# A change to a kernel

A Trainium2 kernel in raw Bass. Each change is traced through the code before it is run; then its result is given, and at the end why.

## The inputs

From the reference program:

~~~python
D_MODEL = 1024
BATCH = 1
SEQ = 256
DEPTH = 1
CHUNK = 64
D_CONV = D_MODEL
CONV_WIDTH = 31
SSM_EXPAND = 2
D_INNER = SSM_EXPAND * D_MODEL
HEAD_DIM = 64
N_SSM_HEADS = D_INNER // HEAD_DIM
D_STATE = 128
N_GROUPS = 4
SSM_CONV_WIDTH = 4
D_XBC = D_INNER + 2 * N_GROUPS * D_STATE
D_FF = ((8 * D_MODEL // 3 + 255) // 256) * 256
IN_COLS = 2 * D_CONV + D_INNER + D_XBC + N_SSM_HEADS + 2 * D_MODEL
NORM_EPS = 1e-6
LN_EPS = 1e-5
DEPTH_2 = 2
N_MIXERS = 2
A_HEADS = 8
A_DK = 128
A_DV = 128
A_CONV = 5
A_W = A_HEADS * A_DK
A_VW = A_HEADS * A_DV
A_CONV_CH = 2 * A_W + A_VW
A_IN = 2 * A_W + 2 * A_VW + 4 * A_HEADS
B_HEADS = 4
B_DK = 128
B_DV = 256
B_RANK = 16
B_TAU = 16.0
B_KW = B_HEADS * B_DK
B_VW = B_HEADS * B_DV
B_IN = 2 * B_KW + 2 * B_VW + 2 * B_RANK
D_FF_2 = 4 * D_MODEL
DEEPNORM_ALPHA = (2 * DEPTH_2) ** 0.25
DEEPNORM_BETA = (8 * DEPTH_2) ** -0.25
RMS_EPS = 1e-6
N_A_LAYERS = (DEPTH_2 + 1) // 2
N_B_LAYERS = DEPTH_2 // 2
F32 = jnp.float32
def setup_inputs(seed=0):
    out = dict(first_inputs(seed))
    for name, value in second_inputs(seed + 1).items():
        if name != "x":
            out[name + "_2"] = value
    return out
def setup_inputs(seed=0):
    import zlib
    import numpy as np
    out = dict(_drawn_inputs(seed))
    spreads = {}
    factors = {'b_ada_mix': 5.066,
     'conv_dw_b': 8.0,
     'conv_ln_w': 3.951,
     'conv_ln_b': 8.0,
     'ssm_conv_b': 8.0,
     'd_skip': 8.0,
     'ssm_norm_w': 2.867,
     'b_ada_ffn': 4.08,
     'a_norm_g_2': 8.0,
     'b_gate_b_2': 5.967,
     'b_norm_g_2': 8.0}
    for name, (base, spread) in spreads.items():
        noise = np.random.default_rng([zlib.crc32(name.encode()), seed]).standard_normal(out[name].shape)
        drawn = base * np.exp(spread * noise) if base else spread * noise
        out[name] = __import__('jax').numpy.asarray(drawn.astype(out[name].dtype))
    for name, factor in factors.items():
        out[name] = (out[name] * factor).astype(out[name].dtype)
    return out
~~~

## The kernel

This version passes the check below. Parts that the changes do not touch are left out, as marked.

~~~python
import math
from contextlib import ExitStack
import concourse.bass as bass
from concourse import mybir
F32 = mybir.dt.float32
F32R = mybir.dt.float32r
I32 = mybir.dt.int32
ALU = mybir.AluOpType
ACT = mybir.ActivationFunctionType
P = 128
T = 256
NT = T // P
D = 1024
DT = D // P
KT = 8
COLS = 256
D_INNER = 2048
NH = 32
# ... lines 19 to 33 left out
class Chain:
    def __init__(self, eng, sem):
        self.eng, self.sem, self.n, self.off = eng, sem, 0, 0
    def link(self, ins):
        self.tick(ins)
        self.wait()
    def tick(self, ins):
        ins.then_inc(self.sem, 1)
        self.n += 1
    def wait(self, back=0):
        self.eng.wait_ge(self.sem, self.n - back + self.off)
    def loop(self, j, per, times):
        self.start, self.per, self.times = self.n, per, times
        self.off = j * per
    def done(self):
        assert self.n - self.start == self.per, (self.n - self.start, self.per)
        self.n, self.off = self.start + self.per * self.times, 0
class Section:
    def __init__(self, name, src, nb, kts=(KT,), lo="vector"):
        self.name, self.src, self.nb, self.kts = name, src, nb, list(kts)
# ... lines 54 to 56 left out
def program(nc, a, out):
# ... lines 58 to 99 left out
    ADA_PLAN = {"ssm_out": (0, 1, 1, 1, 1, 0, 0, 0),
                "ffn_in": (0, 1, 0, 1, 0, 1, 0, 1) + (0,) * 14}
    ADA_FIRST = [("w_ada_mix", b) for b in range(8)]
# ... lines 103 to 109 stand in the diff
        s.pos, s.ada = [], []
        s.g0, s.w0, s.t0, s.o0 = len(order), w, t, o
        s.ahead = before is not None and before.lo == s.lo
        if before:
            before.next = s
        for b in range(s.nb):
            s.pos.append(len(order))
# ... lines 117 to 123 stand in the diff
    before.next = None
    SEC["a_out"].ahead, SEC["a_z"].next = True, None
    for s in SECS:
# ... lines 127 to 133 stand in the diff
    for a_, b_ in zip(SECS, SECS[1:]):
        assert b_.flat or not any(a_.ada[-4:])
    def place(s, b, u):
# ... lines 137 to 155 left out
    with ExitStack() as ctx:
# ... lines 157 to 162 left out
        def sem(name):
            return ctx.enter_context(nc.semaphore(name))
        raw = at("raw", 0, [P, 4, KT, COLS])
# ... lines 166 to 168 left out
        H = at("H", 72, [P, DT, T])
        HH = at("HH", 80, [P, DT, T], F32R)
        HL = at("HL", 88, [P, DT, T], F32R)
# ... lines 172 to 176 left out
        ones = maskf[:, P:2 * P]
# ... lines 178 to 188 left out
        dtt = small("dtt", 2 * NH)
        dat = small("dat", 2 * NH)
        spt = [small(f"spt{i}", 64) for i in range(4)]
# ... lines 192 to 195 left out
        UP = ar("UP", 0, [P, DT, T + CW - 1])
# ... lines 197 to 199 left out
        XBC = ar("XBC", 22, [P, 24, T])
# ... lines 201 to 211 left out
        ADAG = ar("ADAG", 54, [P, D])
# ... lines 213 to 216 left out
        ADR = [ar(f"ADR{i}", (46, 54, 38)[i], [P, 2 * D]) for i in range(ADA_RING)]
        XIN = ar("XIN", 22, [P, NT, D])
        ADA = ar("ADA", 30, [P, 2 * D])
# ... lines 220 to 226 left out
        pm = psum("pm", [P, 4, 512])
        landed = [sem(f"landed{i}") for i in range(4)]
        raw_used = sem("raw_used")
        ada_used = sem("ada_used")
# ... lines 231 to 237 stand in the diff
        ws2 = ar("ws2", 92, [P, DT, NH])
        ws3 = ar("ws3", 93, [P, DT, NH])
        masks = sem("masks")
        par_t, par_ok = sem("par_t"), sem("par_ok")
        silu_c, c_in, c_p = sem("silu_c"), sem("c_in"), sem("c_p")
        ada_part, ada_sum, mod_ok = sem("ada_part"), sem("ada_sum"), sem("mod_ok")
# ... lines 244 to 250 stand in the diff
        block = running.enter_context(nc.Block())
        rows, prow = [], {}
        def param(name, ap, n):
            prow[name] = sum(r[1] for r in rows)
            rows.append((ap, n))
# ... lines 256 to 289 left out
        def ada_src(name, b):
            w = a[name][0].rearrange("(k p) c -> p k c", p=P)
            if b < 8:
                return w[:, b, 0:2 * D]
            return w[:, 2 * (b - 8):2 * (b - 8) + 2, 2 * D:3 * D]
        @block.sync
        def _(sp):
            def slot_free(gb, w):
                if not isinstance(gb, int):
                    sp.wait_ge(raw_used, 2 * (w - 3))
                elif gb >= 4:
                    kind, n = order[gb - 4]
                    if kind == "w":
                        sp.wait_ge(raw_used, 2 * (n + 1))
                    else:
# ... lines 305 to 330 stand in the diff
                k = kt_of(s, u)
                if s.name == "ffn_in":
                    src = s.src(2 * j + u // 2, u % 2)
                elif s.chunks == 1:
                    src = s.src(b)
                else:
                    pair = 2 * j + u // 2 if s.chunks == 2 else j
                    k0 = sum(s.kts[:u % s.chunks])
                    src = s.src.rearrange("(k p) c -> p k c", p=P)[:, k0:k0 + k, ds(pair * COLS, COLS)]
                sp.dma_start(raw[:, slot, 0:k, :], src).then_inc(landed[slot], 16)
                for n in s.ada[b] if s.flat else ():
                    if n >= ADA_SIDE:
                        load_ada(n)
            def with_sides(s, b, u, j):
# ... lines 345 to 350 left out
                if w in SIDES:
                    w_, src, off, done = SIDES[w]
                    sp.dma_start(w_[:], src.rearrange("(k p) c -> p k c", p=P)[:, :, off:off + NH]).then_inc(done, 16)
            SIDES = {3: (ws1, w_in, OFF_DT, dt_in), 6: (ws2, a_in, A_BA, x_in), 8: (ws3, b_in, B_GL, x_in)}
            for n, s in enumerate(SECS):
                over_blocks(sp, s, lambda b, u, last, j, s=s: with_sides(s, b, u, j))
            sp.wait_ge(out_sem, 16 * 2)
        def landed_wait(eng, s, b, u):
            gb = place(s, b, u)
            eng.wait_ge(landed[gb % 4], 16 * (gb // 4 + 1) + (0 if s.flat else 4 * (b - u)))
        def split_hi(act, s, b, u, h):
# ... lines 362 to 366 left out
            act.activation(whi[:, (s.t0 + 2 * u + h) % 4, 0:k], raw[:, place(s, b, u) % 4, 0:k, h * P:h * P + P],
                           ACT.Copy).then_inc(hi_ready, 1)
        def split_lo(v, s, b, u, h):
# ... lines 370 to 375 left out
            v.tensor_tensor(wlo[:, slot, 0:k], raw[:, place(s, b, u) % 4, 0:k, h * P:h * P + P],
                            whi[:, slot, 0:k].bitcast(F32), ALU.subtract).then_inc(raw_used, 1)
# ... lines 378 to 496 left out
        NORM = {}
        for n, (name, mean, src) in enumerate(norm_list):
            NORM[name] = (n, mean, sum(m for _, m, _ in norm_list[:n]), src)
        HN = {"mix": 0, "ffn": 1, "final": 2, "gdn": 3, "ln1_0": 4, "ln2_0": 5, "gla": 6, "ln1_1": 7, "ln2_1": 8}
# ... lines 501 to 513 left out
        def norm_pe(pe, name):
            n, mean, nm, src = NORM[name]
# ... lines 516 to 528 left out
        def norm_act(act, name, shift, dst=None, between=None):
            n, mean, nm, src = NORM[name]
            sq = SQ[name]
            act.preload_act_table_set("natural_log_exp_and_others")
            for k in range(DT):
# ... lines 534 to 537 left out
                act.activation(sq[:, k], src[:, k], ACT.Square).then_inc(n_sq, 1)
# ... lines 539 to 542 left out
            for k in range(DT):
                act.wait_ge(n_t, 8 * n + k + 1)
                if name == "conv":
                    act.activation(H[:, k], sq[:, k], ACT.Silu, bias=shift(k)).then_inc(u_s, 1)
                    act.wait_ge(u_s, k + 1)
                    act.activation(UH[:, k], H[:, k], ACT.Copy).then_inc(u_hi, 1)
                else:
                    d_ = (HH if dst is None else dst)[:, k]
                    if shift is None:
                        act.activation(d_, sq[:, k], ACT.Copy).then_inc(n_hh, 1)
                    else:
                        act.activation(d_, sq[:, k], ACT.Identity, bias=shift(k)).then_inc(n_hh, 1)
        def inv_sqrt(act, dst, x, size, eps, done):
            act.activation(dst, x, ACT.Ln, bias=sc[:, eps:eps + 1], scale=1.0 / size).then_inc(ln_ok, 1)
            ln_count[0] += 1
            act.wait_ge(ln_ok, ln_count[0])
            act.activation(dst, dst, ACT.Exp, scale=-0.5).then_inc(done, 1)
        ln_count = [0]
        def norm_dve(v, name, scale, shift, between=None):
            n, mean, nm, src = NORM[name]
# ... lines 563 to 569 left out
            for k in range(DT):
                v.scalar_tensor_tensor(sq[:, k], src[:, k], scale(k), NR[:, 1], ALU.mult, ALU.mult).then_inc(n_t, 1)
# ... lines 572 to 575 left out
            for k in range(DT):
                if name == "conv":
                    v.wait_ge(u_hi, k + 1)
                    v.tensor_tensor(UL[:, k], H[:, k], UH[:, k].bitcast(F32), ALU.subtract).then_inc(u_lo, 1)
                    continue
                v.wait_ge(n_hh, 8 * HN[name] + k + 1)
                if shift is None:
                    v.tensor_tensor(HL[:, k], sq[:, k], HH[:, k].bitcast(F32), ALU.subtract).then_inc(n_hl, 1)
                else:
                    v.scalar_tensor_tensor(HL[:, k], sq[:, k], shift(k), HH[:, k].bitcast(F32), ALU.add, ALU.subtract)\
                     .then_inc(n_hl, 1)
        def norm_pool(pool, name, shift, dst):
            n = NORM[name][0]
            for k in range(DT):
                pool.wait_ge(n_t, 8 * n + k + 1)
                pool.tensor_scalar(dst[:, k], SQ[name][:, k], shift(k) if shift else 0.0, None, ALU.add)\
                    .then_inc(full_ok, 1)
# ... lines 593 to 629 left out
        VT2 = ar("VT2", 8, [P, NT, D])
# ... lines 631 to 638 left out
        W67 = ar("W67", 64, [P, 2, 2, 2 * P], F32R)
        SS = [ar(f"SS{u}", 68 + 2 * u, [P, NT, T]) for u in range(2)]
        W05 = ar("W05", 84, [P, 3, 2, 2 * P], F32R)
# ... lines 642 to 648 stand in the diff
        xbc_ok = sem("xbc_ok")
        xs_t, xs_ok, cb_p, cb_ok = sem("xs_t"), sem("xs_ok"), sem("cb_p"), sem("cb_ok")
        seg_p, e_ok, m_ok, y_p, y_ok = (sem(k) for k in ("seg_p", "e_ok", "m_ok", "y_p", "y_ok"))
# ... lines 652 to 655 left out
        ysq, ysum, ystd, yn, yhi, ylo = (sem(k) for k in ("ysq", "ysum", "ystd", "yn", "yhi", "ylo"))
        mg_ok = sem("mg_ok")
        hid_lo = sem("hid_lo")
# ... lines 659 to 668 stand in the diff
            "p_p", "ps_ok", "v_p", "vw_p", "xy_ok", "xz_ok", "m2_ok"))
        s1_p, vna_ok, vn1, r_p, rh_ok, s2_p, vn2, go_p, go_h, go_sq, hn_p, hr_ok, hn_t = (sem(k) for k in (
            "s1_p", "vna_ok", "vn1", "r_p", "rh_ok", "s2_p", "vn2", "go_p", "go_h", "go_sq", "hn_p", "hr_ok", "hn_t"))
# ... lines 672 to 677 left out
        cs = small("cs", 8)
        cum = small("cum", 2 * NH)
# ... lines 680 to 697 left out
        def ffn_in_pe(pe):
# ... lines 699 to 712 left out
            pe_section(pe, s, hrhs, free=free, after=rest_sums3, ready=(lambda k: pe.wait_ge(n_hh, 8 * HN["ffn"] + k + 1),
                                                                lambda k: pe.wait_ge(n_hl, 8 * HN["ffn"] + k + 1)))
        @block.gpsimd
        def _(pool):
# ... lines 717 to 720 left out
            pool.nop().then_inc(masks, 1)
# ... lines 722 to 734 left out
            pool.nop().then_inc(masks, 1)
            def lo_section(s):
                split_section(pool, split_lo, s, None)
# ... lines 738 to 743 stand in the diff
            pool.wait_ge(ylo, 16)
            for lv in range(7):
                b = 1 << lv
# ... lines 747 to 756 left out
                c.link(pool.tensor_tensor(gm[:, lv], lm[:, 0], lm[:, 1], ALU.add))
            c.link(pool.memset(on128[:], 1.0 / P))
            pool.nop().then_inc(mask2, 1)
# ... lines 760 to 777 left out
            pool.nop().then_inc(gz, 1)
# ... lines 779 to 781 left out
            def sums_to(dst, lv, d):
                b = 1 << lv
                n_ = P // (2 * b)
                c.link(pool.memset(dst.bitcast(F32), 1.0))
                left, right = (dst.rearrange("p (n t b) -> p n t b", t=2, b=b)[:, :, side] for side in range(2))
# ... lines 787 to 797 left out
                    c.link(pool.tensor_copy(W67[:, tk, d, P:], sides[d]))
            pool.nop().then_inc(w_ok, 1)
            norm_pool(pool, "ln2_0", par_col("ln2_b"), X)
# ... lines 801 to 807 stand in the diff
                if n == 4:
                    act.wait_ge(c_p, 1)
                    act.activation(cs[:], pm[:, 2, 0:DT], ACT.Silu).then_inc(silu_c, 1)
                    act.preload_act_table_set("natural_log_exp_and_others")
                act.dma_start(PRW[p0:p0 + m, i, :], ap).then_inc(par_in, 16)
            for q in range(4):
                act.wait_ge(xt_p, q + 1)
                act.activation(X[:, 2 * q:2 * q + 2], acc[:, q].rearrange("p (d t) -> p d t", d=2), ACT.Copy)\
                   .then_inc(x_ok, 1)
            def conv_b_hi():
                for h in range(2):
# ... lines 819 to 827 stand in the diff
                   .then_inc(acc_free, 1)
            split_section(act, split_hi, SEC["conv_b"], conv_b)
            def a_more(b):
                if b == 0:
                    act.preload_act_table_set("natural_log_exp_and_others")
                    act.wait_ge(dt_in, 16 * 6)
                    act.activation(dtb[:, NH:], dtb[:, NH:], ACT.Exp).then_inc(ez, 1)
                    act.activation(gab[:, 16:32], gab[:, 16:32], ACT.Exp).then_inc(ez, 1)
                elif b == 1:
                    act.wait_ge(sp_x, 1)
                    act.activation(spt[2][:], spt[1][:], ACT.Exp, scale=-1.0).then_inc(sp_e, 1)
            split_section(act, split_hi, SEC["conv_a"], None, extra=a_more)
            def conv_first(s, dst, w, bias):
                def evac(b, u, h, j):
                    tile_done(act, s, b, h)
                    act.activation(dst[:, ds(2 * b + h, 1)], acc[:, out_slot(s, u, h), 0:T], ACT.Identity,
# ... lines 844 to 846 left out
            def xbc_more(b):
                if b == 0:
                    act.wait_ge(dat_ok, 1)
                    act.activation(dtt[:], dtt[:], ACT.Ln).then_inc(lnd_ok, 1)
# ... lines 851 to 861 left out
            def xs_copy(g_, tk):
                act.wait_ge(xs_t, 2 * g_ + tk + 1)
                if g_ == 0 and tk == 0:
                    act.wait_ge(dt_p, 1)
                if g_ > 1:
                    act.wait_ge(y_p, 8 * (g_ - 1))
                act.activation(XT[:, g_ % 2, tk], pm[:, 3], ACT.Copy).then_inc(xs_ok, 1)
            def z_more(b):
# ... lines 870 to 879 left out
                if b in (3, 4):
                    for gi in (2 * b - 6, 2 * b - 5):
                        act.wait_ge(cb_p, gi + 1)
                        act.activation(CB[:, gi], pm[:, 2 + gi % 2, 0:3 * P], ACT.Copy).then_inc(cb_ok, 1)
# ... lines 884 to 893 left out
            def gate_raw(q):
                s = SEC["g"]
                tile_done(act, s, q // 2, q % 2)
                act.activation(G[:, q], acc[:, out_slot(s, q // 2 % 4, q % 2), 0:T], ACT.Copy).then_inc(acc_free, 1)
# ... lines 898 to 904 left out
            for q in range(16):
# ... lines 906 to 923 left out
                if q == 14:
                    for k in range(DT):
                        act.wait_ge(n_t, 8 * NORM["conv"][0] + k + 1)
                        act.activation(CT[:, k], CT[:, k], ACT.Silu, bias=pc("conv_ln_b", k)).then_inc(u_s, 1)
                        if k:
                            act.wait_ge(u_s, k)
                            act.activation(UH[:, k - 1], CT[:, k - 1], ACT.Copy).then_inc(u_hi, 1)
                    act.wait_ge(u_s, DT)
                    act.activation(UH[:, DT - 1], CT[:, DT - 1], ACT.Copy).then_inc(u_hi, 1)
            def conv_more(b):
# ... lines 934 to 940 left out
                elif b == 2:
                    act.wait_ge(w_used, SEC["conv_out"].t0 + 4)
                    for k in range(16):
                        if k % 4 == 0:
                            act.wait_ge(yn, k // 4 + 1)
                        act.activation(YH[:, k], XBC[:, k], ACT.Copy, scale=pc("ssm_norm_w", k)).then_inc(yhi, 1)
                    act.activation(G[:, 8:16], G[:, 8:16], ACT.Sigmoid).then_inc(sgate_ok, 1)
            split_section(act, split_hi, SEC["conv_out"], None, extra=conv_more)
            def merged_hi(b):
                if b % 2 and b > 1:
                    for i in (b - 3, b - 2):
                        act.wait_ge(mg_ok, i + 1)
                        act.activation(UH[:, i], H[:, i], ACT.Copy).then_inc(u_hi, 1)
# ... lines 954 to 1050 left out
            for g in range(2):
# ... lines 1052 to 1060 left out
                for lv in range(1, 7):
# ... lines 1062 to 1067 left out
                    for u in range(2):
                        act.wait_ge(p_p, 14 * g + 2 * lv + u + 1)
                        act.activation(PS[u][:], bank(u, 0), ACT.Copy).then_inc(ps_ok, 1)
# ... lines 1071 to 1107 left out
            for d in range(2):
                act.dma_start(gw[16 * d:16 * d + 16, d, :], a["b_gate_w2_2"][0, d]).then_inc(gw_in, 16)
                act.dma_start(gw[NH:NH + 1, d, :], a["b_gate_b_2"][0, d:d + 1]).then_inc(gw_in, 16)
# ... lines 1111 to 1125 left out
            def gate_hi(q):
                act.wait_ge(la_ok, q + 1)
                act.activation(LAH[:, q], LA[:, q], ACT.Copy).then_inc(lh_ok, 1)
            def qk_more(b):
                if b == 1:
                    act.wait_ge(gl_p, 1)
                    act.activation(glt[0:NH], pm[0:NH, 3, 0:T], ACT.Copy).then_inc(gl_ok, 1)
# ... lines 1133 to 1145 left out
            def head_copy(h):
                act.wait_ge(bo_p, h + 1)
                o_ = pm[:, 2].rearrange("p (e t) -> p e t", e=2)
                act.activation(H[:, 2 * h:2 * h + 2], o_, ACT.Copy).then_inc(hc_ok, 1)
                act.activation(SQX[:, 2 * h:2 * h + 2], o_, ACT.Square).then_inc(bo_ok, 1)
            def head_std(i):
                act.wait_ge(l2_sum, 2 * i + 2)
                inv_sqrt(act, RS[:, 2 * i:2 * i + 2], pm[:, 3].rearrange("p (e t) -> p e t", e=2), T, 0, l2_std)
            def heads_hi(i):
                act.wait_ge(hr2_ok, i + 1)
                act.activation(HH[:, 4 * i:4 * i + 4], H[:, 4 * i:4 * i + 4], ACT.Copy).then_inc(n_hh, 4)
# ... lines 1157 to 1178 left out
            for q in range(4):
                act.wait_ge(ot_p, q + 1)
                act.activation(XOUT[:, q // 2, ds((q % 2) * 512, 512)], pm[:, q], ACT.Copy).then_inc(ot_ok, 1)
# ... lines 1182 to 1185 left out
        def _(v):
            c = Chain(v, vchain)
# ... lines 1188 to 1191 left out
            def ada_step(dst, src, k, first, free):
                if first:
                    ins = v.tensor_scalar(dst, src, cs[:, k:k + 1], None, ALU.mult)
                else:
                    ins = v.scalar_tensor_tensor(dst, src, cs[:, k:k + 1], dst, ALU.mult, ALU.add)
                if free:
                    ins.then_inc(ada_used, 1)
# ... lines 1199 to 1232 stand in the diff
                    r = raw[:, gb % 4].rearrange("p k c -> p (k c)")
                if b < 8:
                    ada_step(ADA2A[:], r, b, b == 0, True)
                else:
                    dst = ADA2B[:] if name == "w_ada_mix" else ADAG[:]
                    ada_step(dst, r[:, 0:D], 2 * (b - 8), b == 8, False)
                    ada_step(dst, r[:, D:], 2 * (b - 8) + 1, False, True)
            def b_more(b):
                for n in SEC["conv_b"].ada[b]:
# ... lines 1242 to 1247 left out
            def softplus(n, x, dst):
                ax, e, s_, = spt[1][:, 0:x.shape[1]], spt[2][:, 0:x.shape[1]], spt[3][:, 0:x.shape[1]]
                if n:
                    c.link(v.scalar_tensor_tensor(ax, x, -1.0, x, ALU.mult, ALU.max))
                    v.nop().then_inc(sp_x, 1)
                v.wait_ge(sp_e, n + 1)
                c.link(v.tensor_scalar(ax, e, 2.0, None, ALU.add))
                c.link(v.reciprocal(ax, ax))
                c.link(v.tensor_tensor(e, e, ax, ALU.mult))
                c.link(v.tensor_tensor(s_, e, e, ALU.mult))
                c.link(v.tensor_scalar(ax, s_, 1.0 / 17, None, ALU.mult))
                for k in range(7, 0, -1):
                    c.link(v.scalar_tensor_tensor(ax, ax, 1.0 / (2 * k + 1), s_, ALU.add, ALU.mult))
                c.link(v.scalar_tensor_tensor(ax, ax, 1.0, e, ALU.add, ALU.mult))
                c.link(v.tensor_scalar(ax, ax, 2.0, None, ALU.mult))
                c.link(v.scalar_tensor_tensor(dst, x, 0.0, ax, ALU.max, ALU.add))
            def steps():
                v.wait_ge(dt_p, 1)
                v.wait_ge(dt_in, 16 * 6)
                for tk in range(NT):
                    c.link(v.tensor_tensor(spt[0][:, tk * NH:tk * NH + NH], pm[:, 2, tk * NH:tk * NH + NH],
                                           dtb[:, 0:NH], ALU.add))
                c.link(v.scalar_tensor_tensor(spt[1][:], spt[0][:], -1.0, spt[0][:], ALU.mult, ALU.max))
                v.nop().then_inc(sp_x, 1)
            def log_decays():
                v.wait_ge(ez, 1)
                for tk in range(NT):
                    c.link(v.scalar_tensor_tensor(dat[:, tk * NH:tk * NH + NH], dtt[:, tk * NH:tk * NH + NH], -1.0,
                                                  dtb[:, NH:], ALU.mult, ALU.mult))
                c.link(v.tensor_copy(DATH[:], dat[:]))
                c.link(v.tensor_tensor(DATL[:], dat[:], DATH[:].bitcast(F32), ALU.subtract))
                c.link(v.tensor_scalar(dtt[:], dtt[:], 1e-37, None, ALU.max))
                c.link(v.tensor_copy(dsk[0:64, NH:], dsk[0:64, 0:NH:2]))
                c.link(v.tensor_copy(dsk[64:P, NH:], dsk[64:P, 1:NH:2]))
                v.nop().then_inc(dat_ok, 1)
# ... lines 1283 to 1291 stand in the diff
            v.wait_ge(acc_free, 8 + 4)
            split_section(v, split_lo, SEC["conv_a"], conv_a, extra=a_more)
            v.wait_ge(ada_used, 8 + 8)
            v.nop().then_inc(rest_part, 1)
            TAPS = [(i, w_) for tiles in ((0, 1, 2, 3), (4, 5), (6, 7)) for w_ in range(CW) for i in tiles]
            tapped, sums, late = {}, {}, []
            def taps(n):
                for _ in range(min(n, len(TAPS))):
                    i, w_ = TAPS.pop(0)
                    src, at_ = UP[:, i, w_:w_ + T], slice(i % 2 * T, i % 2 * T + T)
# ... lines 1302 to 1331 left out
            def xbc_more(b):
                taps(2)
                if b == 3:
                    v.wait_ge(cum_p, 1)
                    v.wait_ge(lnd_ok, 1)
                    v.tensor_tensor(cum[:], dtt[:], pm[:, 2, 0:2 * NH], ALU.subtract).then_inc(bias_ok, 1)
# ... lines 1338 to 1341 left out
                    v.nop().then_inc(mod_ok, 1)
# ... lines 1343 to 1349 left out
            v.nop().then_inc(pm_free, 1)
# ... lines 1351 to 1357 left out
            def y_out(q):
                v.wait_ge(y_p, 2 * q + 2)
                yt, half = XBC[:, q], y_bank(q)
                v.scalar_tensor_tensor(half, yt, dsk[:, NH + q:NH + q + 1], half, ALU.mult, ALU.add).then_inc(y_ok, 1)
                v.wait_ge(y_ok, q + 1)
                v.tensor_tensor(yt, half, Z[:, q], ALU.mult).then_inc(yz_ok, 1)
            v.wait_ge(cb_ok, 4)
            for q in range(16):
# ... lines 1366 to 1368 left out
                if TAPS:
                    taps(8)
                    if not TAPS:
                        c.wait()
                        v.nop().then_inc(conv_ok, 1)
# ... lines 1374 to 1383 left out
                elif q == 15:
# ... lines 1385 to 1387 left out
                    for k in range(DT):
                        v.wait_ge(u_hi, k + 1)
                        v.tensor_tensor(UL[:, k], CT[:, k], UH[:, k].bitcast(F32), ALU.subtract).then_inc(u_lo, 1)
# ... lines 1391 to 1399 left out
            def y_low(k):
                v.wait_ge(yhi, k + 1)
                v.scalar_tensor_tensor(YL[:, k], XBC[:, k], pc("ssm_norm_w", k), YH[:, k].bitcast(F32), ALU.mult,
                                       ALU.subtract).then_inc(ylo, 1)
# ... lines 1404 to 1416 left out
            def ssm_out(b, u, h, j):
# ... lines 1418 to 1425 left out
                v.tensor_tensor(H[:, i], H[:, i], gt, ALU.add).then_inc(mg_ok, 1)
            def merged_lo(i):
                v.wait_ge(u_hi, 8 + i + 1)
                v.tensor_tensor(UL[:, i], H[:, i], UH[:, i].bitcast(F32), ALU.subtract).then_inc(u_lo, 1)
            def ssm_more(b):
                for n in SEC["ssm_out"].ada[b]:
                    ada_rest(n - 8)
                if b == 4:
                    v.wait_ge(ada_used, 8 + 12)
                    v.nop().then_inc(rest_part, 1)
                elif b == 6:
                    v.wait_ge(rest_sum, 2)
                    c.link(v.tensor_tensor(MOD[:, 16:24], pm[:, 3, 0:8], pc("b_ada_mix", 16, 8), ALU.add))
                    v.nop().then_inc(mod1_ok, 1)
# ... lines 1440 to 1446 left out
            def residual(s, scale):
                def evac(b, u, h, j):
# ... lines 1449 to 1451 left out
                    if scale is None:
                        v.scalar_tensor_tensor(xt_, xt_, ALPHA, ot, ALU.mult, ALU.add).then_inc(acc_free, 1)
# ... lines 1454 to 1477 left out
            def ffn_more(b):
                for n in SEC["ffn_in"].ada[b]:
                    ada_rest(n - 8)
                if b == 8:
                    v.wait_ge(ada_used, 8 + 16)
                    v.nop().then_inc(rest_part, 1)
                elif b == 14:
                    v.wait_ge(rest_sum, 3)
                    c.link(v.tensor_tensor(MOD[:, 40:48], pm[:, 3, 0:8], pc("b_ada_ffn", 16, 8), ALU.add))
                    v.nop().then_inc(mod3_ok, 1)
            split_section(v, split_lo, SEC["ffn_in"], ffn_up, extra=ffn_more)
            v.nop().then_inc(hid_ok, 1)
# ... lines 1490 to 1492 left out
            def gates():
# ... lines 1494 to 1502 left out
                v.nop().then_inc(ab_in, 1)
            def gcol(t_, d, tk, h):
                return t_[:, tk, h + 8 * d:h + 8 * d + 1]
            def decay_sides(h):
# ... lines 1507 to 1509 left out
                ins.then_inc(gl_l, 1)
                v.tensor_scalar(GM[:, 2 * h], maskb[:, P:2 * P], gcol(gd, 1, 0, h), None, ALU.mult)
                v.tensor_scalar(GM[:, 2 * h + 1], maskf[:, 0:P], gcol(gd, 0, 1, h), None, ALU.mult).then_inc(gm_l, 1)
# ... lines 1513 to 1520 left out
            for q in range(4):
                v.wait_ge(ee_a, q + 1)
# ... lines 1523 to 1526 left out
            v.wait_ge(ab_ok, 1)
# ... lines 1528 to 1530 left out
            for i in range(2):
                q8 = QKV[:, 8 * i:8 * i + 8]
                v.wait_ge(qk_std, i + 1)
                flat = "p k t -> p (k t)"
                c.link(v.scalar_tensor_tensor(q8.rearrange(flat), q8.rearrange(flat), P ** -0.5 if i == 0 else 1.0,
                                              (KSQ if i else SQX)[:].rearrange(flat), ALU.mult, ALU.mult))
# ... lines 1537 to 1543 stand in the diff
            def beta_side(l, u):
                for hh, h in enumerate(heads(l)):
                    for tk in range(NT):
                        s_ = 2 * hh + tk
                        c.tick(v.tensor_scalar(ATT[u][:, s_], EF[:, 2 * h + tk], gcol(bet, 0, tk, h), None, ALU.mult))
                c.wait()
                for hh, h in enumerate(heads(l)):
                    for tk in range(NT):
                        s_ = 2 * hh + tk
                        c.tick(v.scalar_tensor_tensor(ATT[u][:, s_], EG[:, 2 * h + tk], gcol(bet, 1, tk, h), ATT[u][:, s_],
                                                      ALU.mult, ALU.add))
# ... lines 1555 to 1569 left out
            def head_lo(l):
                v.wait_ge(n_hh, 8 * HN["gdn"] + 2 * l + 2)
                v.tensor_tensor(HL[:, 2 * l:2 * l + 2], H[:, 2 * l:2 * l + 2], HH[:, 2 * l:2 * l + 2].bitcast(F32),
                                ALU.subtract).then_inc(n_hl, 2)
            for u in range(2):
                beta_side(u, u)
            for g in range(2):
# ... lines 1577 to 1589 left out
                for u in range(2):
# ... lines 1591 to 1595 left out
                    v.tensor_tensor(pairs_b1(XY[u]), id_b1, by_pair(bank(u, 0)), ALU.subtract).then_inc(xy_ok, 1)
                for lv in range(1, 7):
                    b = 1 << lv
                    for u in range(2):
                        if lv < 6:
                            v.wait_ge(v_p, 10 * g + 2 * (lv - 1) + u + 1)
                            d_ = alternate(XY[u], b)
                            v.tensor_tensor(d_, d_, natural(bank(u, 1), b), ALU.subtract).then_inc(xy_ok, 1)
                        v.wait_ge(vw_p, 12 * g + 2 * (lv - 1) + u + 1)
                        d_ = alternate(XYT[u], b)
                        v.tensor_tensor(d_, d_, natural(bank(u, 2), b), ALU.subtract).then_inc(xz_ok, 1)
# ... lines 1607 to 1647 left out
            v.wait_ge(full_ok, 8 * FULL["final"] + 8)
            split_section(v, split_lo, SEC["a_out"], residual(SEC["a_out"], None))
            norm_dve(v, "ln1_0", par_col("ln1_g"), par_col("ln1_b"))
            def mlp(k):
# ... lines 1652 to 1663 left out
                v.wait_ge(full_ok, 8 * FULL[f"ln1_{k}"] + 8)
# ... lines 1665 to 1667 left out
            def gate_log(q):
                v.wait_ge(lt_e, 3 * q + 3)
                v.scalar_tensor_tensor(LA[:, q], pm[:, q], 0.0, LT[:, q], ALU.min, ALU.subtract).then_inc(la_ok, 1)
            def gate_lo(q):
                v.wait_ge(lh_ok, q + 1)
                v.tensor_tensor(LAL[:, q], LA[:, q], LAH[:, q].bitcast(F32), ALU.subtract).then_inc(ll_ok, 1)
# ... lines 1674 to 1685 left out
            def decayed(g, i):
# ... lines 1687 to 1692 left out
                def with_side(d, step):
                    s_ = e_[:, d]
# ... lines 1695 to 1700 left out
            def take(g, i):
                h, lv = g // 4, g % 4 * 2 + i
                s_ = 9 * h + lv + 1
# ... lines 1704 to 1707 left out
                if lv == 0:
                    v.wait_ge(sc_p, s_)
# ... lines 1710 to 1713 left out
                v.wait_ge(sc_p, s_ + 1)
                if lv < 7:
                    v.wait_ge(s_ok, s_)
                    m = gm[:, lv]
                    mask = bass.AP(tensor=m.tensor, offset=m.offset, ap=[m.ap[0], [0, 2], [1, P]])
                    v.copy_predicated(half_of(ss[:, 0, 0:P]), mask.bitcast(I32), found(s_)).then_inc(s_ok, 1)
                else:
                    cross = ss[:, 0, P:T]
                    cross = bass.AP(tensor=cross.tensor, offset=cross.offset, ap=[cross.ap[0], [P, 2], [1, P]])
                    v.tensor_copy(cross, found(s_)).then_inc(s_ok, 1)
# ... lines 1724 to 1727 left out
            def normed(i):
                c.wait()
                v.wait_ge(l2_std, i + 1)
# ... lines 1731 to 1734 left out
            def heads_lo(i):
                v.wait_ge(n_hh, 8 * HN["gla"] + 4 * i + 4)
                v.wait_ge(hr2_ok, i + 1)
                v.tensor_tensor(HL[:, 4 * i:4 * i + 4], H[:, 4 * i:4 * i + 4], HH[:, 4 * i:4 * i + 4].bitcast(F32),
                                ALU.subtract).then_inc(n_hl, 4)
# ... lines 1740 to 1756 left out
            v.wait_ge(full_ok, 8 * FULL["ln2_0"] + 8)
# ... lines 1758 to 1761 left out
        def _(pe):
# ... lines 1763 to 1776 left out
            for bk in range(2):
                for i in range(4 * bk, min(4 * bk + 4, NPT)):
                    n = min(P, NPAR - P * i)
# ... lines 1780 to 1792 stand in the diff
            pe_section(pe, SEC["conv_b"], hrhs, ready=h_parts("mix"))
            def small_tok(w_, src, done):
                for tk in range(NT):
                    for k in range(DT):
                        m = pe.matmul(pm[:, 2, tk * NH:tk * NH + NH], src[:, k, tk * P:tk * P + P], w_[:, k],
                                      start=k == 0, stop=k == DT - 1)
                m.then_inc(done, 1)
            pe.wait_ge(full_ok, 8 * FULL["mix"] + 8)
            pe.wait_ge(dt_in, 16 * 6)
            small_tok(ws1, H, dt_p)
            pe_section(pe, SEC["conv_a"], hrhs)
            def xbc_more(b):
                if b == 2:
                    pe.wait_ge(dat_ok, 1)
                    pe.matmul(pm[:, 2, 0:2 * NH], maskf[:, 0:P], dat[:], start=True, stop=True).then_inc(cum_p, 1)
# ... lines 1808 to 1871 left out
            for q in range(16):
# ... lines 1873 to 1877 left out
                elif q == 10:
                    pe.wait_ge(xs_ok, 8)
                    pe.wait_ge(conv_ok, 1)
# ... lines 1881 to 1926 left out
            for q in range(4):
                for i in range(4):
                    s_ = 4 * q + i
# ... lines 1930 to 2185 left out
~~~

## The check

Each version is built for the chip and then run in the instruction-level simulator with its race detector on. The run must end, and the outputs must be finite and agree with the reference within bounds. A version can fail by a data race, a semaphore race, a deadlock, NaN or inf, wrong values, a read of memory that it has not written, or a refusal by the build. The simulator fills memory that was never written with NaN and refuses most reads of bytes that still belong to an earlier tile. The race detector takes semaphore waits and drains, with what follows from them, as order. Queue order serves between TensorE's matmuls and transposes, except in the row-tile case below; on another engine it does not order a compute instruction's write after an earlier compute instruction's read, whatever the distance. It also counts as data races, when nothing orders them, two engines on one PSUM bank and 32-partition quadrant, reads included; two matmuls from different row tiles of one tiling mode into one bank and quadrant; and two Pool instructions in which different Q7 cores both read or both write the same 16 partitions, the cores being counted from each operand's start partition. A wait on an engine's compute instruction covers its earlier compute instructions. Most reads of SBUF or PSUM bytes last written under another tensor's name are refused, padding included.

## Change 1, to the kernel above

~~~diff
--- before.py
+++ after.py
@@ -103,7 +103,7 @@
     ADA_REST = [("w_ada_ffn", b) for b in range(8)] + [("w_ada_mix", b) for b in range(8, 12)] + \
         [("w_ada_ffn", b) for b in range(8, 12)]
     ADA_SIDE, ADA_RING = 16, 3
-    order = []
+    order = [("ada", n) for n in range(4)]
     w = t = o = 0
     before = None
     for s in SECS:
@@ -117,7 +117,7 @@
             order.append(("w", w + b))
             s.ada.append([])
             for _ in range(ADA_PLAN.get(s.name, (0,) * s.nb)[b]):
-                s.ada[b].append(ADA_SIDE + sum(k == "ada" for k, _ in order))
+                s.ada[b].append(ADA_SIDE - 4 + sum(k == "ada" for k, _ in order))
                 order.append(("ada", s.ada[b][-1]))
         w, t, o = w + s.nb, t + 2 * s.nb, o + 2 * s.nb // s.chunks
         before = s
@@ -127,7 +127,7 @@
         s.hi_ahead = True
         s.lo_done = s.ahead or s.name in ("conv_b", "conv_out", "ffn_in")
     ADA_AT = {n: i for i, (k, n) in enumerate(order) if k == "ada"}
-    assert len(ADA_AT) + ADA_SIDE == len(ADA_FIRST) + len(ADA_REST)
+    assert len(ADA_AT) - 4 + ADA_SIDE == len(ADA_FIRST) + len(ADA_REST)
     for i in range(4):
         SEC["conv_b"].ada[i].append(8 + i)
         SEC["conv_a"].ada[i].append(12 + i)
@@ -231,7 +231,7 @@
         hi_ready = sem("hi_ready")
         w_used = sem("w_used")
         acc_free = sem("acc_free")
-        vchain, achain, gchain = sem("vchain"), sem("achain"), sem("gchain")
+        vchain, gchain = sem("vchain"), sem("gchain")
         par_in, x_in, dt_in = sem("par_in"), sem("x_in"), sem("dt_in")
         ada_in = [sem(f"ada_in{i}") for i in range(ADA_RING)]
         ws1 = ar("ws1", 91, [P, DT, NH])
@@ -244,7 +244,7 @@
         xt_p, x_ok = sem("xt_p"), sem("x_ok")
         n_xc, n_mean, n_sq, n_sum, n_std, n_t, n_hh, n_hl = (sem(f"norm_{k}") for k in
                                                    ("xc", "mean", "sq", "sum", "std", "t", "hh", "hl"))
-        ln_ok, full_ok, conv_ok, o_ok = sem("ln_ok"), sem("full_ok"), sem("conv_ok"), sem("o_ok")
+        ln_ok, full_ok, conv_ok = sem("ln_ok"), sem("full_ok"), sem("conv_ok")
         evac_a = sem("evac_a")
         out_sem = sem("out_sem")
         running = ExitStack()
@@ -305,26 +305,28 @@
                         sp.wait_ge(ada_used, n + 1)
             def load_ada(n):
                 name, b = (ADA_FIRST + ADA_REST)[n]
-                if n < ADA_SIDE:
-                    if n >= ADA_RING:
+                if 4 <= n < ADA_SIDE:
+                    if n >= 4 + ADA_RING:
                         sp.wait_ge(ada_used, n - ADA_RING + 1)
-                    sp.dma_start(ADR[n % ADA_RING][:], ada_src(name, b)).then_inc(ada_in[n % ADA_RING], 16)
+                    sp.dma_start(ADR[(n - 4) % ADA_RING][:], ada_src(name, b)).then_inc(ada_in[(n - 4) % ADA_RING], 16)
                     return
                 gb = ADA_AT[n]
                 slot_free(gb, None)
-                dst = raw[:, gb % 4].rearrange("p k c -> p (k c)").rearrange("p (k c) -> p k c", k=2)
+                dst = raw[:, gb % 4].rearrange("p k c -> p (k c)")
+                if b >= 8:
+                    dst = dst.rearrange("p (k c) -> p k c", k=2)
                 sp.dma_start(dst, ada_src(name, b)).then_inc(landed[gb % 4], 16)
-            load_ada(0)
-            load_ada(1)
+            for n in range(4):
+                load_ada(n)
             sp.dma_start(XIN[:], a["x"][0].rearrange("(t p) d -> p t d", p=P)).then_inc(x_in, 16)
-            load_ada(2)
+            for n in range(4, 7):
+                load_ada(n)
             sp.dma_start(dtb[:, 0:NH], bcast(a["dt_bias"][0], NH)).then_inc(dt_in, 16)
             sp.dma_start(dtb[:, NH:], bcast(a["a_log"][0], NH)).then_inc(dt_in, 16)
             sp.dma_start(dsk[:, 0:NH], bcast(a["d_skip"][0], NH)).then_inc(dt_in, 16)
             sp.dma_start(gab[:, 0:16], bcast(a["a_dt_bias_2"][0].rearrange("d h -> (d h)"), 16)).then_inc(dt_in, 16)
             sp.dma_start(gab[:, 16:32], bcast(a["a_alog_2"][0].rearrange("d h -> (d h)"), 16)).then_inc(dt_in, 16)
-            for n in range(3, 8):
-                load_ada(n)
+            load_ada(7)
             def load(s, b, u, j):
                 slot = place(s, b, u) % 4
                 slot_free(s.pos[b] if s.flat else b + s.g0, b + s.w0)
@@ -642,7 +644,7 @@
         gw = at("gw", 72, [NH + 1, 2, 512])
         glt = at("glt", 76, [NH + 1, T])
         XOUT = ar("XOUT", 0, [P, NT, D])
-        dt_p, sp_x, sp_e = sem("dt_p"), sem("sp_x"), sem("sp_e")
+        dt_p, sp_x, sp_e, sp_r, dt_ok = (sem(k) for k in ("dt_p", "sp_x", "sp_e", "sp_r", "dt_ok"))
         ez = sem("ez")
         rest_part, rest_sum = sem("rest_part"), sem("rest_sum")
         u_s, u_hi, u_lo = sem("u_s"), sem("u_hi"), sem("u_lo")
@@ -659,10 +661,10 @@
         mask2 = sem("mask2")
         yz_ok, hid_ok = sem("yz_ok"), sem("hid_ok")
         qkv_ok, ba_p, bet_ok, qkn_ok = (sem(k) for k in ("qkv_ok", "ba_p", "bet_ok", "qkn_ok"))
-        l2_sq, l2_sum, l2_std = (sem(k) for k in ("l2_sq", "l2_sum", "l2_std"))
+        l2_sum, l2_std = (sem(k) for k in ("l2_sum", "l2_std"))
         qk_sq, qk_sum, qk_free, qk_std, hs_ok = (sem(k) for k in ("qk_sq", "qk_sum", "qk_free", "qk_std", "hs_ok"))
-        gl_l, gm_l, eg_p, ee_a, ab_p, ab_ok, ab_in, br_p, br_ok, qb_ok = (sem(k) for k in (
-            "gl_l", "gm_l", "eg_p", "ee_a", "ab_p", "ab_ok", "ab_in", "br_p", "br_ok", "qb_ok"))
+        gl_l, gm_l, eg_p, ee_a, ab_p, ab_ok, ab_in, br_p, br_ok = (sem(k) for k in (
+            "gl_l", "gm_l", "eg_p", "ee_a", "ab_p", "ab_ok", "ab_in", "br_p", "br_ok"))
         vt_p, vt_ok, kk_p, kq_p, at_ok, kx_ok, qd_ok, dx_ok, am_ok, id_ok = (sem(k) for k in (
             "vt_p", "vt_ok", "kk_p", "kq_p", "at_ok", "kx_ok", "qd_ok", "dx_ok", "am_ok", "id_ok"))
         p_p, ps_ok, v_p, vw_p, xy_ok, xz_ok, m2_ok = (sem(k) for k in (
@@ -738,6 +740,20 @@
             pool.wait_ge(mod0_ok, 1)
             pool.wait_ge(n_hl, 8)
             norm_pool(pool, "mix", mod_col(0), H)
+            ax, e, s_ = spt[1][:], spt[2][:], spt[3][:]
+            pool.wait_ge(sp_r, 1)
+            c.link(pool.tensor_tensor(e, e, ax, ALU.mult))
+            c.link(pool.tensor_tensor(s_, e, e, ALU.mult))
+            c.link(pool.tensor_scalar(ax, s_, 1.0 / 17, None, ALU.mult))
+            for k in range(7, 0, -1):
+                c.link(pool.tensor_scalar(ax, ax, 1.0 / (2 * k + 1), None, ALU.add))
+                c.link(pool.tensor_tensor(ax, ax, s_, ALU.mult))
+            c.link(pool.tensor_scalar(ax, ax, 1.0, None, ALU.add))
+            c.link(pool.tensor_tensor(ax, ax, e, ALU.mult))
+            c.link(pool.tensor_scalar(ax, ax, 2.0, None, ALU.mult))
+            c.link(pool.tensor_scalar(e, spt[0][:], 0.0, None, ALU.max))
+            c.link(pool.tensor_tensor(dtt[:], e, ax, ALU.add))
+            pool.nop().then_inc(dt_ok, 1)
             lo_section(SEC["xbc"])
             lo_section(SEC["z"])
             lo_section(SEC["g"])
@@ -801,7 +817,6 @@
             norm_pool(pool, "ln1_1", par_col("ln1_b", 8), X)
         @block.scalar
         def _(act):
-            c = Chain(act, achain)
             act.dma_start(CIN[:], vec(a["c"][0])).then_inc(c_in, 16)
             act.preload_act_table_set("silu_and_others")
             for n, (ap, p0, i, m) in enumerate(pieces):
@@ -819,9 +834,6 @@
                     split_hi(act, SEC["conv_b"], 0, 0, h)
             act.wait_ge(ada_used, 1)
             norm_act(act, "mix", mod_col(0), between=conv_b_hi)
-            def o_hi(i):
-                act.wait_ge(o_ok, i + 1)
-                act.activation(HH[:], H[:], ACT.Copy).then_inc(n_hh, 8)
             def conv_b(b, u, h, j):
                 tile_done(act, SEC["conv_b"], b, h)
                 act.activation(G[:, ds(2 * b + h, 1)], acc[:, out_slot(SEC["conv_b"], u, h), 0:T], ACT.Sigmoid)\
@@ -1199,34 +1211,38 @@
                 else:
                     c.link(ins)
             for n, (name, b) in enumerate(ADA_FIRST):
-                v.wait_ge(ada_in[n % ADA_RING], 16 * (n // ADA_RING + 1))
+                if n < 4:
+                    v.wait_ge(landed[n], 16)
+                    r = raw[:, n].rearrange("p k c -> p (k c)")
+                else:
+                    v.wait_ge(ada_in[(n - 4) % ADA_RING], 16 * ((n - 4) // ADA_RING + 1))
+                    r = ADR[(n - 4) % ADA_RING][:]
                 if n:
                     v.wait_ge(ada_used, n)
-                ada_step(ADA[:], ADR[n % ADA_RING][:], b, b == 0, True)
-            v.wait_ge(ada_used, len(ADA_FIRST))
-            v.nop().then_inc(ada_part, 1)
+                if n < 7:
+                    ada_step(ADA[:], r, b, b == 0, True)
+            for half in range(2):
+                cols_ = slice(half * D, half * D + D)
+                v.scalar_tensor_tensor(ADA[:, cols_], r[:, cols_], cs[:, 7:8], ADA[:, cols_], ALU.mult, ALU.add)\
+                 .then_inc(ada_used if half else ada_part, 1)
             for bk in range(2):
                 v.wait_ge(par_t, bk + 1)
                 m = min(512, NPAR - 512 * bk)
                 v.tensor_copy(par[:, 512 * bk:512 * bk + m], pm[:, 2 * bk, 0:m]).then_inc(par_ok, 1)
             split_lo(v, SEC["conv_b"], 0, 0, 0)
-            v.wait_ge(ada_sum, 1)
+            v.wait_ge(ada_sum, 2)
             v.wait_ge(par_ok, 2)
             c.link(v.tensor_tensor(MOD[:, 0:16], pm[:, 3, 0:16], pc("b_ada_mix", 0, 16), ALU.add))
             c.link(v.scalar_tensor_tensor(MOD[:, 8:16], MOD[:, 8:16], 1.0, pc("norm_mix_w", 0, 8), ALU.add, ALU.mult))
             v.nop().then_inc(mod0_ok, 1)
             norm_dve(v, "mix", mod_col(8), mod_col(0), lambda: split_lo(v, SEC["conv_b"], 0, 0, 1))
-            def o_lo(i, name):
-                v.nop().then_inc(o_ok, 1)
-                v.wait_ge(n_hh, 8 * HN[name] + 8)
-                v.tensor_tensor(HL[:], H[:], HH[:].bitcast(F32), ALU.subtract).then_inc(n_hl, 8)
             def ada_rest(n):
                 name, b = ADA_REST[n]
                 n8 = n + len(ADA_FIRST)
                 v.wait_ge(ada_used, n8)
                 if n8 < ADA_SIDE:
-                    v.wait_ge(ada_in[n8 % ADA_RING], 16 * (n8 // ADA_RING + 1))
-                    r = ADR[n8 % ADA_RING][:]
+                    v.wait_ge(ada_in[(n8 - 4) % ADA_RING], 16 * ((n8 - 4) // ADA_RING + 1))
+                    r = ADR[(n8 - 4) % ADA_RING][:]
                 else:
                     gb = ADA_AT[n8]
                     v.wait_ge(landed[gb % 4], 16 * (gb // 4 + 1))
@@ -1283,9 +1299,13 @@
             def a_more(b):
                 if b == 0:
                     steps()
-                elif b == 2:
-                    softplus(0, spt[0][:, 0:2 * NH], dtt[:])
+                elif b == 1:
+                    v.wait_ge(sp_e, 1)
+                    c.link(v.tensor_scalar(spt[1][:], spt[2][:], 2.0, None, ALU.add))
+                    c.link(v.reciprocal(spt[1][:], spt[1][:]))
+                    v.nop().then_inc(sp_r, 1)
                 elif b == 3:
+                    v.wait_ge(dt_ok, 1)
                     log_decays()
                 for n in SEC["conv_a"].ada[b]:
                     ada_rest(n - 8)
@@ -1537,7 +1557,6 @@
                 if i == 0:
                     v.wait_ge(br_ok, 4)
                     c.link(v.tensor_tensor(QB[:], QKV[:, 0:8], QB[:], ALU.mult))
-                    v.nop().then_inc(qb_ok, 1)
             v.nop().then_inc(qkn_ok, 1)
             v.wait_ge(vt_p, 4)
             v.wait_ge(mask2, 1)
@@ -1780,13 +1799,14 @@
                     m = pe.transpose(pm[:, 2 * bk, (i % 4) * P:(i % 4) * P + n], PRW[0:n, i, :], ident[0:n, 0:n])
                 m.then_inc(par_t, 1)
             def ada_sums(n, src, done, i0=0):
-                for i in range(n):
-                    m = pe.matmul(pm[:, 3, i:i + 1], src[:, i0 + i * P:i0 + i * P + P], ones[:, 0:1], start=True, stop=True)
+                for i in range(i0, i0 + n):
+                    m = pe.matmul(pm[:, 3, i:i + 1], src[:, i * P:i * P + P], ones[:, 0:1], start=True, stop=True)
                 m.then_inc(done, 1)
-            for _ in range(8):
+            for _ in range(6):
                 pe.matmul(acc[:, 3, 0:T], ones, maskf[:, 0:T], start=True, stop=True)
-            pe.wait_ge(ada_part, 1)
-            ada_sums(16, ADA, ada_sum)
+            for half in range(2):
+                pe.wait_ge(ada_used if half else ada_part, 8 if half else 1)
+                ada_sums(8, ADA, ada_sum, 8 * half)
             def h_parts(name):
                 return (lambda k: pe.wait_ge(n_hh, 8 * HN[name] + k + 1),
                         lambda k: pe.wait_ge(n_hl, 8 * HN[name] + k + 1))
~~~

### Trace

1. Hunks in order.
 - `order` starts with four ("ada", n) entries. Ada numbering and the length assert subtract 4.
 - `achain`, `o_ok`, `l2_sq`, `qb_ok`, `o_hi`, `o_lo` and the scalar-side `Chain` go.
 - `load_ada`: n 0 to 3 land in `raw`, n 4 to 15 in `ADR[(n-4)%3]`. The SP issue order changes.
 - `sp_r` and `dt_ok` are new semaphores.
 - Pool gets the dt softplus polynomial on `spt`, `dtt`.
 - Vector: the first ada loop reads `raw` or `ADR`. Step 7 is split in halves, incrementing `ada_part` and then `ada_used`. `ada_sum` is awaited at 2.
 - `ada_rest` gets the new ring index. `a_more` has a new b == 1 part and a `dt_ok` wait at b == 3. The `qb_ok` nop goes.
 - PE: `ada_sums` takes a block index, there are six warm-up matmuls, and two sum passes write bank `pm[:, 3]`.

2. Numbering. The first in-section ada entry sees four "ada" items, so n = 16 - 4 + 4 = 16. `ADA_PLAN` holds 4 + 4 ones, so the last is 23 and `ADA_AT` has 12 keys. The assert reads 12 - 4 + 16 = 24 against 8 + 16 = 24. `conv_b` now starts at `g0` = 4, so every raw slot keeps its residue mod 4 and every landed target rises by 16, which matches the one extra DMA on each slot. `place` is left out; the printed callers use `% 4` and `gb // 4 + 1`, both consistent with a shift of four.

3. Raw slots. For n = 0, `gb = ADA_AT[0]` = 0 and `slot_free` adds no wait below 4. `raw[:, 0]` flattened is 8*256 = 2048 columns, and `ada_src` with b < 8 gives `[P, 2D]`, also 2048. For n >= 16 all entries have b of 8 to 11, so they take the k=2 view as before. The `conv_b` block 0 load has gb = 4 and `order[0]` = ("ada", 0), so it waits `ada_used` >= 1. Block 3 has gb = 7 and waits for 4. Can vector's `v.wait_ge(landed[n], 16)` be met by the wrong DMA? The second increment on `landed[n]` is issued only after `ada_used` >= n + 1, which follows that wait. The overwrite of `raw` is also ordered after its reader by the same count. The Trainium skill's DMA page asks for the full 16 and for no two DMAs in flight on one semaphore; both hold.

4. The ADR ring. n = 4, 5, 6 use ADR 0, 1, 2 with no wait. n = 7 uses ADR 0 after `ada_used` >= 5, which is n = 4 consumed. n = 10 uses ADR 0 after >= 8. n = 15 uses ADR 2 after >= 13, which is n = 12 consumed. Reader targets: n = 7 waits `ada_in[0]` >= 32; n = 8 waits `ada_in[1]` >= 16*(4//3+1) = 32; n = 15 waits `ada_in[2]` >= 64, the fourth load after 6, 9, 12. All agree. SP waits for 5 before the `conv_b` loads, and vector needs only loads 0 to 4 and `cs` for that, so no cycle appears.

5. Does the rotated ring collide with another tensor? The last users were ADR 2 = n 14 and ADR 0 = n 15; now ADR 1 = n 14 and ADR 2 = n 15. `ADR[2]` lies at 38 to 46 KiB and `XBC` at 22 to 46, so XBC tiles 16 to 23 lie over n = 15's data. Vector reads it in `a_more(3)` after `log_decays()`, so `dat_ok`, awaited by ScalarE at xbc block 0, does not cover that read. The write of tile 16 comes only at xbc block 8. Before that, PE must have reused the accumulators of every conv_a tile, which vector evacuates, and must run the rest sums after `v.wait_ge(ada_used, 8 + 8)` and `rest_part`. The exact PE block of that wait is among the left-out lines. Vector's `xbc_more` consumes the sums and sets `mod_ok` inside this section, and the order appears to hold with several blocks of slack. This stays the residual risk.

6. Step 7 in halves. Both halves follow `v.wait_ge(ada_used, 7)`, so the `ADA` read-modify-write sees n = 6. `r` is `ADR[0][:]`. Half 0 covers columns 0:1024 and raises `ada_part` to 1; half 1 covers 1024:2048 and raises `ada_used` to 8. PE reads blocks 0 to 7 after the first and 8 to 15 after the second, so its reads never meet a column still being written. n = 10's DMA over ADR 0 waits for 8, which covers half 0 too, since a wait on an engine's compute instruction covers its earlier compute instructions. `ada_rest(0)` waits 8, so the removed `v.wait_ge(ada_used, len(ADA_FIRST))` leaves nothing unguarded.

7. PSUM. The two passes write columns 0 to 7 and 8 to 15 of `pm[:, 3]`; vector reads 0:16 after `ada_sum` >= 2. Does the second pass's `start=True` harm the first? The skill's PSUM page says that it clears bits, not data, and nothing accumulates here. Meanwhile vector copies parameters from banks 0 and 2, not 3. The printed later readers use `pm[:, 3, 0:8]`, which needs i0 = 0; any left-out caller passing `i0` cannot be checked.

8. Softplus hand-over. `steps()` writes `spt[0]` (2*32 = 64 columns, all of it) and `spt[1]`, then `sp_x`. ScalarE writes `spt[2]` and raises `sp_e`. Vector at b == 1 waits for it, so overwriting `spt[1]` follows ScalarE's read. It writes e + 2 and its reciprocal through `c.link`, so the `sp_r` nop issues after completion. A nop alone signals dispatch only, as the PSUM page warns, but the chain wait before it closes that. Pool then sees `spt[0]`, `spt[1]` and, through vector, `spt[2]`.

9. Pool arithmetic. e becomes e/(e+2), s is its square, ax = s/17, then for k = 7 to 1 (ax + 1/(2k+1))*s, (ax + 1)*e, doubled; max(x, 0) goes into `e` after its last use, and the sum into `dtt`. This equals `softplus`. Operands are SBUF only and start on partition 0; each step is linked. `spt[3]` is written before it is read. `dt_ok` follows a linked op, and vector's read and in-place max of `dtt` follow `dt_ok`; ScalarE's Ln follows `dat_ok`. The later `softplus(1, ...)` still waits `sp_e` >= 2 and comes after `dt_ok`.

10. Deadlock? Pool waits `sp_r` after `norm_pool(pool, "mix", ...)` has raised `full_ok`, which PE needs for `dt_p`. Vector at b == 1 waits for ScalarE's `a_more(1)`, which needs `sp_x` from vector's b == 0. Even if ScalarE's extra follows the hi split of block 2, that needs `w_used` for block 0 only, whose lo is already done by vector and whose accumulators ScalarE freed in `conv_b`. Pool's delayed `lo_section(SEC["xbc"])` is not needed by conv_a. No cycle.

11. Removed names. The printed uses of `o_ok`, `qb_ok` and the ScalarE `c` all go with the diff; `l2_sq` has no printed use. Left-out uses cannot be checked. Semaphores fall by two net.

12. Weighing. No printed line yields a fault. The riskiest new access is n = 15 in `ADR[2]` under the later XBC tiles, ordered by `rest_part`, partly unseen. The `raw` reuse closes through `sp.wait_ge(ada_used, n + 1)`, and the Pool polynomial through `sp_r` and `dt_ok`. The forecast is a pass, with a data race as the leading alternative.

Verdict before the run: it passes the check (chance of passing: 83 in 100).

### Result

The version passed the check. It also gave the right result on a Trainium2 chip.

## Why change 1 passed

A near version failed with a data race:

~~~text
RaceCondition: Single-core race (core 0)
WRITE(ADR0_93) without proper synchronization with prior op WRITE(ADR0_93) that updates ada_in0 to 32, but this WRITE only waited on ada_in0 >= 16. Both are SDMA packets (numbered per (queue, engine) ring, over the whole run, in the order their producers registered them): prior is packets on HWDGE queue of SP (qSPDynamicHW) engines 0,1,2,3,4,5,6,7,8,9,10,11,12,13,14,15 (#13 on engine 0); current is packets on HWDGE queue of SP (qSPDynamicHW) engines 0,1,2,3,4,5,6,7,8,9,10,11,12,13,14,15 (#15 on engine 0): same ring (engine 0), but no packet from #13 up to (not including) #15 carries DMB or WB, [cut]
[cut]
~~~

From that version to this one:

~~~diff
--- before.py
+++ after.py
@@ -328,6 +328,4 @@
             sp.dma_start(gab[:, 16:32], bcast(a["a_alog_2"][0].rearrange("d h -> (d h)"), 16)).then_inc(dt_in, 16)
             load_ada(7)
-            for n in range(3, 8):
-                load_ada(n)
             def load(s, b, u, j):
                 slot = place(s, b, u) % 4
@@ -1227,7 +1225,5 @@
                 cols_ = slice(half * D, half * D + D)
                 v.scalar_tensor_tensor(ADA[:, cols_], r[:, cols_], cs[:, 7:8], ADA[:, cols_], ALU.mult, ALU.add)\
-                 .then_inc(ada_part, 1)
-            v.wait_ge(ada_part, 2)
-            v.nop().then_inc(ada_used, 1)
+                 .then_inc(ada_used if half else ada_part, 1)
             for bk in range(2):
                 v.wait_ge(par_t, bk + 1)
@@ -1810,5 +1806,5 @@
                 pe.matmul(acc[:, 3, 0:T], ones, maskf[:, 0:T], start=True, stop=True)
             for half in range(2):
-                pe.wait_ge(ada_part, half + 1)
+                pe.wait_ge(ada_used if half else ada_part, 8 if half else 1)
                 ada_sums(8, ADA, ada_sum, 8 * half)
             def h_parts(name):
~~~

The tightest place is the reuse of `ADR[0]`. Load 4 fills it with no wait. Load 7 refills it after `sp.wait_ge(ada_used, n - ADA_RING + 1)`, that is 5, which follows vector's wait for `ada_in[0]` at 16. Load 10 waits for 8, which the second half of step 7 raises. Guards therefore exist only from n = 7 on (`if n >= 4 + ADA_RING:`), and loads 4 to 6 are safe only because each is issued once, before load 7.

The near version kept `for n in range(3, 8):` with `load_ada(n)` after `load_ada(7)`. Its second load 4 writes `ADR[0]` with no wait while load 7 may be in flight. The message shows this: the prior write brings `ada_in0` to 32, the current one had only 16 behind it. Thirteen SP DMAs precede load 7 (4 + 1 + 3 + 5), so #13 is likely load 7, and #15 the repeated load 4, with load 3 between. The final version drops that loop.

The rule is in the message, and the Trainium skill's DMA page agrees: two DMA writes of the same bytes on one queue or ring are not ordered; a completion wait is needed. The other hunks, which rework the half-sum handover, are not what that message reports.

The trace in hindsight. The forecast was right. Step 4 decided it: the ring waits 5, 8 and 13 and the reader targets 32, 32 and 64 recount correctly. It took for granted that loads 4 to 6 are issued once; the printed SP lines bear that out, and this is the point the near version broke. 

Step 5 rests partly on left-out PE lines, step 7 on unseen callers of `ada_sums`, step 9 on the unprinted later `softplus` call, step 10 on the unprinted body of `split_section`, and step 11 on unseen uses of removed names. The pass settles these for the simulator: no race over `ADR[2]` and `XBC`, no deadlock, no missing name. The chip run, with the right result, is separate evidence.

To carry over. When a prefetch ring's first fills carry no wait, list every issue of each load in queue order after rewriting the issue sequence: a leftover repeat of an unguarded load races with the guarded refill of the same slot, since the DMA queue does not order the two.
